# A change to a kernel

A Trainium2 kernel in Tile. Each change is traced through the code before it is run; then its result is given, and at the end why.

## The inputs

From the reference program:

~~~python
D_MODEL = 2048
BATCH = 1
SEQ = 512
DEPTH = 1
DEC_BATCH = 1
DEC_SEQ = 64
PAST_LEN = 1024
CHUNK = 64
N_META = 16
EPS = 1e-6
GLA_HEADS = 4
GLA_DK = D_MODEL // 16
GLA_DV = D_MODEL // 8
GLA_RANK = 16
GLA_TAU = 16.0
GLA_BLOCK = CHUNK
SB_HEAD_DIM = 128
SB_HEADS = D_MODEL // 256
SB_Q_BLOCK = 128
GLA_QK = GLA_HEADS * GLA_DK
GLA_V = GLA_HEADS * GLA_DV
SB_W = SB_HEADS * SB_HEAD_DIM
IN_SIZES = (GLA_QK, GLA_QK, GLA_V, GLA_V, GLA_RANK, SB_W, SB_W, SB_W, SB_W, D_MODEL, D_MODEL)
IN_SPLITS = tuple(int(s) for s in np.cumsum(IN_SIZES)[:-1])
IN_COLS = int(sum(IN_SIZES))
kernel_name = "gla_stickbreak_hybrid_stream_step"
_first_inputs = setup_inputs
_narrow_inputs = setup_inputs
_drawn_inputs = setup_inputs
def setup_inputs(seed: int = 0) -> dict:
    key = jax.random.key(seed)
    ks = jax.random.split(key, 16)
    f32 = jnp.float32
    nrm = lambda k, shape, scale: jax.random.normal(k, shape, f32) * scale
    return {
        "x_prompt": nrm(ks[0], (BATCH, SEQ, D_MODEL), 1.0),
        "x_sample": nrm(ks[1], (DEC_BATCH, DEC_SEQ, D_MODEL), 1.0),
        "cache_sb_k": nrm(ks[2], (DEPTH, DEC_BATCH, PAST_LEN, SB_HEADS, SB_HEAD_DIM), 1.0),
        "cache_sb_v": nrm(ks[3], (DEPTH, DEC_BATCH, PAST_LEN, SB_HEADS, SB_HEAD_DIM), 1.0),
        "state_gla": nrm(ks[4], (DEPTH, DEC_BATCH, GLA_HEADS, GLA_DK, GLA_DV), 1.0),
        "meta_tokens": nrm(ks[5], (N_META, D_MODEL), 1.0),
        "pre_gain": 1.0 + nrm(ks[6], (DEPTH, D_MODEL), 0.01),
        "w_in": nrm(ks[7], (DEPTH, D_MODEL, IN_COLS), D_MODEL ** -0.5),
        "w_a2": nrm(ks[8], (DEPTH, GLA_RANK, GLA_QK), GLA_RANK ** -0.5),
        "b_a": nrm(ks[9], (DEPTH, GLA_QK), 0.01),
        "gla_gain": 1.0 + nrm(ks[10], (DEPTH, GLA_HEADS, GLA_DV), 0.01),
        "w_up_gla": nrm(ks[11], (DEPTH, GLA_V, D_MODEL), GLA_V ** -0.5),
        "w_up_sb": nrm(ks[12], (DEPTH, SB_W, D_MODEL), SB_W ** -0.5),
        "w_o": nrm(ks[13], (DEPTH, D_MODEL, D_MODEL), D_MODEL ** -0.5),
        "post_gain": 1.0 + nrm(ks[14], (DEPTH, D_MODEL), 0.01),
    }
def setup_inputs(seed=0):
    import zlib
    import numpy as np
    out = dict(_first_inputs(seed))
    spreads = {}
    factors = {}
    for name, (base, spread) in spreads.items():
        noise = np.random.default_rng([zlib.crc32(name.encode()), seed]).standard_normal(out[name].shape)
        drawn = base * np.exp(spread * noise) if base else spread * noise
        out[name] = __import__('jax').numpy.asarray(drawn.astype(out[name].dtype))
    for name, factor in factors.items():
        out[name] = (out[name] * factor).astype(out[name].dtype)
    return out
def setup_inputs(seed=0):
    out = dict(_narrow_inputs(seed))
    wider = {'pre_gain': 4.35, 'b_a': 12.0, 'gla_gain': 11.1, 'post_gain': 8.85}
    for name, times in wider.items():
        mean = out[name].mean()
        out[name] = (mean + times * (out[name] - mean)).astype(out[name].dtype)
    return out
def setup_inputs(seed=0):
    import zlib
    import numpy as np
    out = dict(_drawn_inputs(seed))
    spreads = {}
    factors = {}
    for name, (base, spread) in spreads.items():
        noise = np.random.default_rng([zlib.crc32(name.encode()), seed]).standard_normal(out[name].shape)
        drawn = base * np.exp(spread * noise) if base else spread * noise
        out[name] = __import__('jax').numpy.asarray(drawn.astype(out[name].dtype))
    for name, factor in factors.items():
        out[name] = (out[name] * factor).astype(out[name].dtype)
    return out
~~~

## The kernel

This version passes the check below. Parts that the changes do not touch are left out, as marked.

~~~python
from contextlib import ExitStack
import numpy as np
import concourse.bass as bass
import concourse.tile as tile
from concourse import mybir
from concourse._compat import with_exitstack
F32 = mybir.dt.float32
F32R = mybir.dt.float32r
BF16 = mybir.dt.bfloat16
I32 = mybir.dt.int32
AF = mybir.ActivationFunctionType
ALU = mybir.AluOpType
PSUM = bass.MemoryType.PSUM
P = 128
D = 2048
SEQ, META, DEC, PAST = 512, 16, 64, 1024
TP = META + SEQ
T = TP + DEC
TO = T - META
GH, DK, DV = 4, 128, 256
SH, SD = 8, 128
KT = D // P
EPS = 1e-6
# ... lines 24 to 28 left out
HW = T // 2
GC = 640
def constants():
    i = np.arange(P)
    ident = np.eye(P)
# ... lines 34 to 36 left out
    for h in LEVELS:
        t = np.array([b * 2 * h + h + j for b in range(P // (2 * h)) for j in range(h)])
        ok = (i[:, None] // (2 * h) == t[None, :] // (2 * h)) & (i[:, None] % (2 * h) < h)
        lev.append(ok.astype(float))
    lev.append(np.eye(P))
    reset = np.ones(GC)
    reset[[0, 128, 256, 384, 512, 576]] = 0.0
    reset = np.broadcast_to(reset, (P, GC))
    return np.ascontiguousarray(np.concatenate([ident, tri, neg] + lev + [reset], axis=1).astype(np.float32))
BLK = 7
# ... lines 47 to 56 stand in the diff
            n *= x
        if eng == "pe":
            if name == "transpose":
                return 0.11
            dt = ins[0].dtype
            return max(0.215, n * 1.67e-3) if dt == F32 else max(0.11, n * 0.42e-3)
        if eng == "act":
# ... lines 64 to 67 left out
    def note(self, eng, name, args, kw):
        aps = [x for x in list(args) + list(kw.values()) if isinstance(x, bass.AP)]
        out = kw["out"] if "out" in kw else args[0]
        ins = [x for x in aps if x is not out]
        names = [x.tensor.name for x in ins]
        if "dma" in name:
# ... lines 74 to 84 stand in the diff
        start = self.free.get(eng, 0.0)
        for x in names + [out.tensor.name]:
            start = max(start, self.ready.get(x, 0.0) + (0.0 if eng == "pe" and x == out.tensor.name else 0.1))
        end = start + self.cost(eng, name, out, ins)
# ... lines 89 to 95 stand in the diff
            {"gen": gen, "ready": self.last, "cond": None, "eng": None, "wait": False, "slack": slack, "lead": lead}
        )
    def due(self, e):
        return max(e["ready"] + e["slack"], self.free.get(e["eng"], 0.0)) - e["lead"]
    def run(self):
        while self.streams:
            able = []
            for e in self.streams:
                if e["cond"] and not e["cond"]():
                    e["wait"] = True
                    continue
                if e["wait"]:
                    e["ready"], e["wait"] = max(e["ready"], self.last), False
# ... lines 109 to 115 stand in the diff
                e["cond"], e["eng"] = x
                e["ready"], e["wait"] = self.last, False
            except StopIteration:
# ... lines 119 to 121 left out
        self.plan, self.key, self.engine = plan, key, engine
# ... lines 123 to 133 left out
def hybrid_step_kernel(ctx: ExitStack, tc: tile.TileContext, a, o):
    nc = tc.nc
    plan = Plan()
    sync, act, dve, pool, pe = (
        Engine(plan, key, e)
        for key, e in (("sp", nc.sync), ("act", nc.scalar), ("dve", nc.vector), ("pool", nc.gpsimd), ("pe", nc.tensor))
    )
    class Region:
        def __init__(self, name, side="left", space=None):
            kw = {"side": side} if space is None else {"side": side, "space": space}
            self.guard = tc.tile_pool(name=name, bufs=1, reuse_waits="tile", **kw)
            self.pool = self.guard.__enter__()
            self.held = {}
        def tile(self, shape, dtype, name, tag=None, bufs=1):
            x = self.pool.tile(shape, dtype, name=name, tag=tag or name, bufs=bufs)
# ... lines 149 to 155 stand in the diff
    ms = tc.manual_schedule()
    ms.__enter__()
    act.preload_act_table_set("natural_log_exp_and_others")
    cst = Region("cst")
    ident = cst.tile([P, P], F32, "ident")
    sync.dma_start(out=ident, in_=a["consts"][:, 0:P])
    one = cst.tile([P, 1], F32, "one")
    dve.memset(one, 1.0)
    rawp = Region("rawp")
    pools = {}
    class Banks:
# ... lines 167 to 171 left out
        def take(self, box, key):
            i = min(self.idle, key=lambda x: self.when[x])
            self.idle.remove(i)
            box[key] = self.region.tile([P, 512], F32, f"b{i}")
            box[key, "i"] = i
            plan.ready[box[key].tensor.name] = self.when[i]
        def get(self, box, key):
            yield (lambda: self.quota > 0), "pe"
            self.quota -= 1
            self.take(box, key)
        def spare(self):
            return len(self.idle) - self.quota
        def put(self, box, key):
            i = box[key, "i"]
            self.idle.append(i)
            self.when[i] = plan.last
# ... lines 188 to 190 left out
    banks = Banks(8, 4)
    scratch = {}
    def dram(key, cols, rows=P):
        scratch[key] = tc.dram_tile([rows, cols], F32, name="d_" + "_".join(map(str, key)))
        return scratch[key]
    def load(out, src):
        sync.dma_start(out=out, in_=src)
        plan.last = max(plan.last, plan.ready[out.tensor.name])
    loads, units, preps, split_at = [], [], [], []
    state = {"load": 0, "prep": 0, "loads": 0, "hi": 0, "conv": 0, "pe": 0}
    queue, slower = [], []
    def next_load():
        if state["load"] < state["loads"]:
            loads[state["load"]]()
            state["load"] += 1
    def after(eng, f, line=queue):
        line.append((plan.last, eng, f))
    def raw_tile():
        return rawp.tile([P, 8, 2 * P], F32, "raw", bufs=3)
    def add_load(box, key, src, c0, k0):
        def f():
            box[key] = raw_tile()
            sync.dma_start(
                out=box[key],
                in_=src[k0 * P : (k0 + 8) * P, c0 : c0 + 2 * P].rearrange("(k p) c -> p k c", p=P),
            )
        loads.append(f)
    def convert():
        while state["hi"] < len(units):
            i = state["hi"]
            u = units[i]
            yield lambda: i < state["pe"] + 4 and state["prep"] >= u["prep"] and u["loaded"]()
            src = u["src"]()
            plan.last = max(plan.last, plan.ready[src.tensor.name])
            yield "act"
            u["hi"] = pools["ring"].tile([P, 4, P], F32R, "whi", bufs=4)
            u["lo"] = pools["ring"].tile([P, 4, P], F32R, "wlo", bufs=4)
            act.copy(u["hi"], src)
            state["hi"] += 1
    def remain():
        while state["conv"] < len(units):
            yield lambda: state["hi"] > state["conv"]
            u = units[state["conv"]]
            plan.last = plan.ready[u["hi"].tensor.name]
            yield "dve"
            dve.tensor_sub(u["lo"], u["src"](), u["hi"].bitcast(F32))
            split_at.append(plan.last)
            if u["post"]:
                u["post"]()
            state["conv"] += 1
    def combine():
        while state["prep"] < len(preps):
            when, u, f = preps[state["prep"]]
            yield lambda: when() and state["conv"] >= u
            t = max(plan.ready[x.tensor.name] for x in f(None))
            plan.last = max(t, split_at[u - 1] if u else 0.0)
            yield "pool"
            plan.free["pool"] = max(plan.free.get("pool", 0.0), plan.last)
            f(pool)
            state["prep"] += 1
    def multiply():
        while state["pe"] < len(units):
            u = units[state["pe"]]
            yield (lambda: state["conv"] > state["pe"] and banks.spare() >= u["banks"] and u["need"]()), "pe"
            u["mm"](u["hi"], u["lo"])
            state["pe"] += 1
    def follow(line):
        while True:
# ... lines 259 to 265 stand in the diff
    def passes(bank, hi, lo, xhi, xlo, first, last):
        for n, (w, x) in enumerate(((hi, xhi), (hi, xlo), (lo, xhi))):
            pe.matmul(bank, w, x, start=first and n == 0, stop=last and n == 2, skip_group_check=True)
    def strassen(src, c0, kh, blocks, n, put, need=None, hooks={}):
        box = {}
# ... lines 271 to 279 left out
        u0, p0, kq = len(units), len(preps), kh // 4
        def loaded(x="b"):
# ... lines 282 to 295 left out
        for name, blk in PRODUCTS:
            for q in range(kh // 4):
                def get(name=name, q=q):
                    return source(name)[:, q * 4 : q * 4 + 4]
                def mm(hi, lo, name=name, blk=blk, q=q):
                    if q == 0 and name not in ONTO:
                        banks.take(box, name)
                    if q == 0 and name in hooks:
                        hooks[name]()
                    bank = box[ONTO.get(name, name)][:, :n]
                    for k in range(4):
                        xhi, xlo = blocks(blk, q * 4 + k)
                        passes(
                            bank, hi[:, k], lo[:, k], xhi, xlo,
                            q == 0 and k == 0 and name not in ONTO, q == kh // 4 - 1 and k == 3,
                        )
                    if q == kh // 4 - 1:
                        done(name, bank)
                def ready(name=name, blk=blk):
                    first = {"W12": "W11", "S4": "S2"}.get(name)
                    return (first is None or (first, "out") in box) and (need is None or need(blk))
                last = q == kh // 4 - 1
                post = next_load if last and (name == "S4" or (name == "S2" and kh == 8)) else None
# ... lines 319 to 323 left out
                box[key] = pools["ev"].tile([P, HW], F32, key)[:, :n]
# ... lines 325 to 348 left out
    hp = Region("hp")
# ... lines 350 to 352 left out
    for blk in range(BLK):
# ... lines 354 to 356 left out
    def in_pair(c0, keys, kind):
        wide = kind == "wide"
        n, x0 = (HW, 0) if wide else (TO // 2, 8)
        outs = {}
        def put(ct, half, f, last):
            if ct not in outs:
                outs[ct] = pools["ev"].tile([P, T], F32, "out", bufs=3)
            t = outs[ct]
            if wide:
                pieces = ((8 * half, 0, 8), (META + 288 * half, 8, HW))
            else:
                pieces = ((288 * half, 0, 288),)
            for d, s0, s1 in pieces:
                f(t[:, d : d + s1 - s0], slice(s0, s1))
            if last:
                done(ct)
        def done(ct):
            cols = T if wide else TO
            t = outs.pop(ct)[:, :cols]
            d = dram(keys[ct], cols)
            def store():
                sync.dma_start(out=d, in_=t)
                saved.add(keys[ct])
            if kind == "silu":
                for c in range(0, TO, TO // 2):
                    silu(t[:, c : c + TO // 2], store if c else None)
            elif kind == "query":
                after("act", lambda: (act.mul(t, t, SD**-0.5), store()))
            else:
                store()
        def silu(x, then):
            e = []
            def size():
                e.append(pools["ev"].tile([P, TO // 2], F32, "e"))
                dve.scalar_tensor_tensor(e[0], x, -1.0, x, op0=ALU.mult, op1=ALU.min)
            def mul():
                pool.tensor_mul(x, x, e[0])
                if then:
                    then()
# ... lines 396 to 407 left out
        before = list(pairs[-2:])
        pairs.append(keys)
        def need(blk):
# ... lines 411 to 432 left out
    def rsqrt(r, v, t):
        act.activation(r, v, AF.Ln)
        act.activation(r, r, AF.Exp, scale=-0.5)
        dve.tensor_mul(t, r, r)
# ... lines 437 to 443 stand in the diff
        ((0, 128, xp[120:248]),),
        ((0, 40, xp[248:288]), (64, 40, xs_[24:64])),
# ... lines 446 to 460 stand in the diff
    next_load()
# ... lines 462 to 483 stand in the diff
    banks.take(box, "gr1")
    banks.take(box, "gr2")
    gr1, gr2 = box["gr1"], box["gr2"]
    def put(k, blk, src):
        hi, lo = (x[:, k] for x in h[blk])
        act.copy(hi, src)
        dve.tensor_sub(lo, src, hi.bitcast(F32))
    def sums(k, x11, x12, x21, x22, t2):
        for blk, src in ((T1, x11), (T2, t2), (T3, x12), (T4, x21)):
            put(k, blk, src)
        for kt, bank, blk in ((k, gr1, H11), (k + 8, gr1, H21), (k, gr2, H11), (k, gr2, T1), (k + 8, gr2, H22)):
# ... lines 495 to 499 left out
    for k in range(8):
        base = st.tile([P, 4, HW], F32, "base", bufs=2)
        x11, x21, x22, x12 = (base[:, i] for i in range(4))
        for kt, first, second in ((k, x11, x12), (k + 8, x21, x22)):
            banks.take(box, "t1")
# ... lines 505 to 516 stand in the diff
            banks.put(box, "t1")
            banks.put(box, "t2")
        for blk, src in ((H11, x11), (H21, x21), (H22, x22)):
            put(k, blk, src)
        t2 = st.tile([P, HW], F32, "t2", bufs=2)
        pool.tensor_sub(x11, x12, x11)
# ... lines 523 to 533 left out
    grs = pools["ev"].tile([P, T], F32, "out", bufs=3)[:16]
# ... lines 535 to 537 left out
    banks.put(box, "gr1")
    banks.put(box, "gr2")
    d_gr = dram(("gr",), T, 16)
    sync.dma_start(out=d_gr, in_=grs)
    made = set()
    opnd = {}
# ... lines 544 to 549 stand in the diff
            f(outs[ct][:, half * halves : half * halves + halves], slice(0, halves))
            if last:
                done(2 * p + ct, outs.pop(ct), got[ct])
# ... lines 553 to 570 stand in the diff
        def f():
            dve.tensor_mul(t, t, s)
            sync.dma_start(out=d, in_=t)
            made.update(((x, c) for x in ("gated", "stored")))
        after("dve", f, slower)
    m_tiles = {}
    def m_part(c, x, t0, n):
        at = (2 * (c % 2) + x) * TO + t0
        return m_tiles[c // 2][:, at : at + n]
    def done_sb(c, t, s):
        s, yg = s
        def f():
            dve.tensor_mul(t, t, s)
            after("pool", g, slower)
        def g():
            pool.tensor_add(t, t, yg)
            made.add(("gated", KT + c))
            after("act", hi, slower)
        def hi():
            if c // 2 not in m_tiles:
                m_tiles[c // 2] = block(M_TAGS[c // 2])
            act.copy(m_part(c, 0, 0, TO), t)
            after("dve", lo, slower)
        def lo():
# ... lines 595 to 601 stand in the diff
    for p in range(8):
        up_pair(a["w_up_gla"][0], p, "og", done_gla)
    n_gla = len(units)
# ... lines 605 to 655 stand in the diff
        gr = r.tile([16, T], F32, "gr")
        reset = r.tile([P, GC], F32, "reset")
        sync.dma_start(out=wa2, in_=a["w_a2"][0])
        sync.dma_start(out=reset, in_=a["consts"][:, 3 * P + 512 : 3 * P + 512 + GC])
        load(gr, d_gr)
        yield
        box = {}
        for hh in range(GH):
# ... lines 664 to 690 left out
        st = gst[hh]
# ... lines 692 to 701 left out
        act.activation(x, x, AF.Exp, scale=sc16)
# ... lines 703 to 707 left out
        plan.last = max(plan.last, plan.free["pool"])
        box = {}
# ... lines 710 to 718 left out
        sc = st["sc"][:, :w].rearrange("p (c b s h) -> p c b s h", c=n, s=2, h=h)[:, :, :, 1, :]
# ... lines 720 to 731 left out
        st = gst[hh]
        k, q, sc = st["k"], st["q"], st["sc"]
        box = {}
# ... lines 735 to 748 left out
        for hh in range(GH):
# ... lines 750 to 756 left out
        box = {}
# ... lines 758 to 768 left out
    def tokens(t, src, skip=0):
# ... lines 770 to 775 left out
        st = gst[hh] = {}
# ... lines 777 to 783 left out
    def gla_head(hh):
        r = bg["r"]
        if hh not in gst:
            yield lambda: ("gq", hh) in saved and ("gk", hh) in saved
            gla_fetch(hh)
        st = gst[hh]
        k, cs, q = st["k"], st["cs"], st["q"]
        plan.last = max(plan.last, st["at"])
        sc = st["sc"] = r.tile([P, GC], F32, "sc")
# ... lines 793 to 801 left out
        act.activation(ec, cs, AF.Exp, scale=sc16)
        for lo, hi, n in ((0, 512, 128), (512, GC, 64)):
# ... lines 804 to 808 left out
        end = r.tile([P, 6], F32, "end")
        act.activation(kd, kd, AF.Exp, scale=sc16)
# ... lines 811 to 816 left out
        plan.last = t
        qe = q
# ... lines 819 to 823 left out
        at = plan.last
        plan.last = t
        yield from turned(kd, CHUNKS, kn, "act")
        st["v1"] = r.tile([P, GC], F32, "x1")
        st["vn1"] = r.tile([P, 5, P], F32, "v1")
        tokens(st["v1"], scratch["gv", 2 * hh + 1])
        plan.last = max(t, at)
        yield
        gdone.add(("v1", hh))
# ... lines 833 to 841 stand in the diff
                yield from turned(v0, CHUNKS, vn, "dve")
            else:
                vn = st["vn1"]
                yield lambda: ("vn1", hh) in gdone
            def rows(c):
                return (slice(0, P), c) if c < 4 else (slice(64 * (c - 4), 64 * (c - 3)), 4)
# ... lines 848 to 860 left out
            yield from banks.get(box, "c")
            ob, b2, b3 = box["o"], box["b"], box["c"]
            pe.matmul(b3[:, :P], kn[rows(5)], vn[rows(5)], start=True, stop=True)
            for c in range(6):
                nt = P if c < 4 else META if c == 4 else 64
                lo = c * P if c < 5 else 576
# ... lines 867 to 873 stand in the diff
            act.copy(ot[:, : 512 - META], ob[:, META:])
# ... lines 875 to 889 stand in the diff
        if all((x, hh + 1) in saved for x in ("gk", "gq")):
            gla_fetch(hh + 1)
        plan.last = t
        sq = [r.tile([P, GC], F32, "v1")[:, :TO], q[:, :TO]]
        yield "act"
        act.activation(sq[0], o_t[0][:, :TO], AF.Square)
# ... lines 896 to 906 left out
        rs, v = sq
        act.activation(rs, v, AF.Ln)
        yield "act"
        act.activation(rs, rs, AF.Exp, scale=-0.5)
# ... lines 911 to 915 left out
        dve.scalar_tensor_tensor(rs, v, 1.5, rs, op0=ALU.add, op1=ALU.mult)
# ... lines 917 to 920 left out
        plan.last = max(plan.last, at)
# ... lines 922 to 930 left out
    ORDER = "DEABC"
# ... lines 932 to 995 left out
        box = {}
# ... lines 997 to 1019 left out
        st = sst[i]
# ... lines 1021 to 1024 left out
        def mm(at, n, w, x, stop=True):
            pe.matmul(z[:, at : at + n], w, x, start=fresh[0], stop=stop, skip_group_check=True)
            fresh[0] = False
# ... lines 1028 to 1048 left out
        def add(x, c0, n, y, d0):
            pool.tensor_add(L[x][:, c0 : c0 + n], L[x][:, c0 : c0 + n], L[y][:, d0 : d0 + n])
# ... lines 1051 to 1063 left out
        st = sst[i]
# ... lines 1065 to 1083 left out
        st = sst[i]
        w = st["w" + which]
        vn = st["vn"] if which in "ABC" else None
        first = [which == "A"]
        def mm(out, at, n, v, x):
            pe.matmul(out[:, at : at + n], v, x, start=first[0], stop=False, skip_group_check=True)
            first[0] = False
# ... lines 1091 to 1103 left out
    def sb_chain(i, which):
        r = bg["r"]
        n = SPANS[which]
        at = ORDER.index(which)
# ... lines 1108 to 1113 left out
        st = sst[i]
# ... lines 1115 to 1122 left out
        act.activation(t, t, AF.Exp, scale=-1.0)
# ... lines 1124 to 1129 left out
        hi = r.tile([P, 512], F32R, "h")[:, :n]
        lo = r.tile([P, 512], F32R, f"t{seq % 2}")[:, :n]
# ... lines 1132 to 1153 left out
        if which == "E":
            yield "act"
            st["os"] = r.tile([P, DEC], F32, "os")
# ... lines 1157 to 1163 left out
            dve.tensor_mul(y[:, SEQ:], st["os"], y[:, SEQ:])
# ... lines 1165 to 1169 left out
    def split(key, blk, src, tags):
        tag = tags[blk]
        free = n_in - 14 + LAST_USE[tag[:2]] if key == "og" else n_in
        yield (lambda: state["pe"] >= free), "act"
        t = block(tag)
        hi, lo = opnd[key, blk] = [t[:, x * 1152 : (x + 1) * 1152].rearrange("p (k t) -> p k t", k=4) for x in range(2)]
        act.copy(hi, src)
        yield "dve"
        dve.tensor_sub(lo, src, hi.bitcast(F32))
        if key == "og":
# ... lines 1180 to 1205 stand in the diff
        bg["lmask"] = r.tile([P, 512], F32, "lmask")
        bg["ones"] = r.tile([P, P], F32, "ones")
        pool.memset(bg["ones"], 1.0)
        load(bg["lmask"], a["consts"][:, 3 * P : 3 * P + 512])
        yield
        plan.add(gla_side(), SLACK)
        for hh in range(GH):
# ... lines 1213 to 1219 left out
        c2 = r.tile([P, 512], F32, "t0")[:, : 2 * P].rearrange("p (a b) -> p a b", a=2)
# ... lines 1221 to 1225 left out
        dve.tensor_copy(bg["ident_b"], ident)
        for g in (sb_small(), sb_pre(), sb_past(), sb_chains(0), sb_chains(1)):
            plan.add(g, SLACK)
# ... lines 1229 to 1314 stand in the diff
    "cache_sb_v": (1, 1, PAST, SH, SD), "state_gla": (1, 1, GH, DK, DV), "meta_tokens": (META, D),
    "pre_gain": (1, D), "w_in": (1, D, 11280), "w_a2": (1, 16, 512), "b_a": (1, 512), "gla_gain": (1, GH, DV),
    "w_up_gla": (1, 1024, D), "w_up_sb": (1, 1024, D), "w_o": (1, D, D), "post_gain": (1, D),
}
_OUTS = {
    "y_p": (1, SEQ, D), "y_s": (1, DEC, D), "k_p": (1, 1, TP, SH, SD), "v_p": (1, 1, TP, SH, SD),
    "gla_p": (1, 1, GH, DK, DV), "k_s": (1, 1, DEC, SH, SD), "v_s": (1, 1, DEC, SH, SD), "gla_s": (1, 1, GH, DK, DV),
}
def kernel(**inputs):
# ... lines 1324 to 1326 left out
    arrays, ins, outs = {}, {}, {}
# ... lines 1328 to 1330 left out
    for name, arr in arrays.items():
        ins[name[3:]] = nc.dram_tensor(name, arr.shape, mybir.dt.from_np(arr.dtype), kind="ExternalInput").ap()
    for name, shape in _OUTS.items():
        outs[name] = nc.dram_tensor(f"out_{name}", shape, F32, kind="ExternalOutput").ap()
# ... lines 1335 to 1338 left out
~~~

## The check

Each version is built for the chip and then run in the instruction-level simulator with its race detector on. The run must end, and the outputs must be finite and agree with the reference within bounds. A version can fail by a data race, a semaphore race, a deadlock, NaN or inf, wrong values, a read of memory that it has not written, or a refusal by the build. The simulator fills memory that was never written with NaN and refuses most reads of bytes that still belong to an earlier tile. Tile gives a tile its slot at its first write; tiles of one tag take their slots in the order in which the code first writes them, while other ready work may be reordered; a deadlock over slots is found when the kernel is built.

## Change 1, to the kernel above

~~~diff
--- before.py
+++ after.py
@@ -47,10 +47,11 @@
 H11, H21, H22, T1, T2, T3, T4 = range(7)
 PRODUCTS = (("W11", H11), ("W22", T4), ("S3", T3), ("S1", T1), ("S2", T2), ("W12", H21), ("S4", H22))
 ONTO = {"W12": "W11", "S4": "S1"}
-SLACK = 0.2
+SLACK = 0.5
 class Plan:
     def __init__(self):
         self.free, self.ready, self.used, self.last, self.streams = {}, {}, {}, 0.0, []
+        self.base, self.now = {}, 0.0
     def cost(self, eng, name, out, ins):
         n = 1
         for x in out.shape[1:]:
@@ -74,11 +75,11 @@
             size = 4.0
             for x in out.shape:
                 size *= x
-            start = max([self.last, self.free.get(eng, 0.0)] + [self.ready.get(x, 0.0) for x in names + [out.tensor.name]])
+            start = max([self.now, self.free.get(eng, 0.0)] + [self.ready.get(x, 0.0) for x in names] + [self.base.get(out.tensor.name, 0.0)])
             self.free[eng] = start + 0.5
             self.free["dma"] = max(self.free.get("dma", 0.0), start + 1.9) + size / 350e3
             end = self.free["dma"] + 1.8
-            self.ready[out.tensor.name] = end
+            self.ready[out.tensor.name] = max(self.ready.get(out.tensor.name, 0.0), end)
             for x in names:
                 self.used[x] = max(self.used.get(x, 0.0), end)
             return
@@ -89,7 +90,7 @@
         self.free[eng] = end
         for x in names + [out.tensor.name]:
             self.used[x] = max(self.used.get(x, 0.0), end)
-        self.ready[out.tensor.name] = end
+        self.ready[out.tensor.name] = self.base[out.tensor.name] = end
         self.last = end
     def add(self, gen, slack=0.0, lead=0.0):
         self.streams.append(
@@ -109,7 +110,7 @@
                 able.append(e)
             assert able, "streams wait for each other"
             e = min(able, key=self.due)
-            self.last = e["ready"]
+            self.last = self.now = e["ready"]
             try:
                 x = next(e["gen"])
                 x = x if isinstance(x, tuple) else (x, None) if callable(x) else (None, x)
@@ -149,7 +150,7 @@
             held = self.held.setdefault(tag or name, [])
             held.append(x.tensor.name)
             if len(held) > bufs:
-                plan.ready[held[-1]] = plan.used.get(held[-1 - bufs], 0.0) + 0.1
+                plan.ready[held[-1]] = plan.base[held[-1]] = plan.used.get(held[-1 - bufs], 0.0) + 0.1
             return x
         def close(self):
             self.guard.__exit__(None, None, None)
@@ -259,7 +260,7 @@
             yield lambda: bool(line) or state["pe"] == len(units)
             if not line:
                 return
-            t, eng, f = line.pop(0)
+            t, eng, f = line.pop(min(range(len(line)), key=lambda i: line[i][0]))
             plan.last = t
             yield eng
             f()
@@ -437,7 +438,7 @@
         dve.scalar_tensor_tensor(t, t, -0.5, v, op0=ALU.mult, op1=ALU.mult)
         dve.scalar_tensor_tensor(r, t, 1.5, r, op0=ALU.add, op1=ALU.mult)
     st = Region("st", "right")
-    xt = st.tile([P, 5, D], F32, "xt")
+    xt = [st.tile([P, D], F32, f"xt{i}") for i in range(5)]
     xp, xs_ = a["x_prompt"][0], a["x_sample"][0]
     parts = (
         ((0, 8, a["meta_tokens"][0:8]), (8, 120, xp[0:120])),
@@ -446,15 +447,20 @@
         ((0, 8, a["meta_tokens"][8:16]), (8, 120, xp[288:408])),
         ((0, 104, xp[408:512]), (104, 24, xs_[0:24])),
     )
-    pool.memset(xt[32:64, 2], 0.0)
+    pool.memset(xt[2][32:64], 0.0)
+    pool.memset(xt[2][96:128], 0.0)
     for i in range(5):
         for r0, n, src in parts[i]:
-            (sync if i % 2 == 0 else act).dma_start(out=xt[r0 : r0 + n, i], in_=src)
+            (sync if i % 2 == 0 else act).dma_start(out=xt[i][r0 : r0 + n], in_=src)
     wgr = raw_tile().rearrange("p a b -> p (a b)")[:, : KT * 16].rearrange("p (k c) -> p k c", c=16)
     sync.dma_start(out=wgr, in_=a["w_in"][0][:, C_GR : C_GR + 16].rearrange("(k p) c -> p k c", p=P))
     gainT = cst.tile([P, KT], F32, "gainT")
+    ggain = cst.tile([P, GH, 2], F32, "ggain")
+    nba = cst.tile([P, GH], F32, "nba")
     with nc.allow_non_contiguous_dma(reason="small"):
         act.dma_start(out=gainT, in_=a["pre_gain"][0].rearrange("(k p) -> p k", p=P))
+        sync.dma_start(out=nba, in_=a["b_a"][0].rearrange("(h p) -> p h", p=P))
+        sync.dma_start(out=ggain, in_=a["gla_gain"][0].rearrange("h (j p) -> p h j", p=P))
     gr_w = rawp.tile([P, 8, 2 * P], F32R, "raw", bufs=3).rearrange("p a b -> p (a b)")
     gr_hi = gr_w[:, : KT * 16].rearrange("p (k c) -> p k c", c=16)
     gr_lo = gr_w[:, KT * 16 : 2 * KT * 16].rearrange("p (k c) -> p k c", c=16)
@@ -462,22 +468,32 @@
     box = {}
     ss = cst.tile([P, 5, 4], F32, "ss")
     sv = cst.tile([P, 3, 5], F32, "sv")
-    for i in (1, 0, 3, 2, 4):
-        r = slice(0, P if i != 2 else 104)
+    def squares(i, split):
         for j in range(4):
-            x = xt[r, i, j * 512 : (j + 1) * 512]
+            x = xt[i][:, j * 512 : (j + 1) * 512]
             banks.take(box, "j")
-            if j < 3:
-                act.activation(box["j"][r], x, AF.Square, accum_out=ss[r, i, j : j + 1])
+            if j < split:
+                act.activation(box["j"], x, AF.Square, accum_out=ss[:, i, j : j + 1])
             else:
-                dve.tensor_mul(box["j"][r], x, x)
-                dve.reduce_sum(ss[r, i, j : j + 1], box["j"][r], axis=mybir.AxisListType.X)
+                dve.tensor_mul(box["j"], x, x)
+                dve.reduce_sum(ss[:, i, j : j + 1], box["j"], axis=mybir.AxisListType.X)
             banks.put(box, "j")
-        v, t, rs = (sv[r, j, i : i + 1] for j in range(3))
-        dve.reduce_sum(v, ss[r, i], axis=mybir.AxisListType.X)
+    def scale(i, n):
+        v, t, rs = (sv[:, j, i : i + n] for j in range(3))
+        dve.reduce_sum(v, ss[:, i : i + n], axis=mybir.AxisListType.X)
         dve.tensor_scalar(v, v, 1.0 / D, EPS, op0=ALU.mult, op1=ALU.add)
         rsqrt(rs, v, t)
-        dve.tensor_scalar(xt[r, i], xt[r, i], rs, None, op0=ALU.mult)
+        for x in range(n):
+            dve.tensor_scalar(xt[i + x], xt[i + x], rs[:, x : x + 1], None, op0=ALU.mult)
+    squares(1, 4)
+    squares(0, 4)
+    squares(3, 4)
+    scale(0, 2)
+    squares(2, 4)
+    squares(4, 3)
+    scale(2, 2)
+    scale(4, 1)
+    dve.tensor_scalar(nba, nba, -1.0, None, op0=ALU.mult)
     act.copy(gr_hi, wgr)
     dve.tensor_sub(gr_lo, wgr, gr_hi.bitcast(F32))
     next_load()
@@ -505,12 +521,12 @@
             banks.take(box, "t2")
             b1, b2 = box["t1"], box["t2"]
             c = slice(kt * P, (kt + 1) * P)
-            pe.transpose(b1[:, 0:128], xt[:, 0, c], ident)
-            pe.transpose(b1[:, 128:256], xt[:, 1, c], ident)
-            pe.transpose(b1[:, 256:296], xt[0:40, 2, c], ident[0:40, 0:40])
-            pe.transpose(b2[:, 0:128], xt[:, 3, c], ident)
-            pe.transpose(b2[:, 128:256], xt[:, 4, c], ident)
-            pe.transpose(b2[:, 256:296], xt[64:104, 2, c], ident[64:104, 64:104])
+            pe.transpose(b1[:, 0:128], xt[0][:, c], ident)
+            pe.transpose(b1[:, 128:256], xt[1][:, c], ident)
+            pe.transpose(b1[:, 256:296], xt[2][0:40, c], ident[0:40, 0:40])
+            pe.transpose(b2[:, 0:128], xt[3][:, c], ident)
+            pe.transpose(b2[:, 128:256], xt[4][:, c], ident)
+            pe.transpose(b2[:, 256:296], xt[2][64:104, c], ident[64:104, 64:104])
             g = gainT[:, kt : kt + 1]
             act.mul(first, b1[:, :HW], g)
             dve.tensor_scalar(second, b2[:, :HW], g, None, op0=ALU.mult)
@@ -544,6 +560,7 @@
     halves = TO // 2
     def up_pair(src, p, key, done):
         outs, got = {}, {}
+        depth = 2 if key == "og" else 4
         def put(ct, half, f, last):
             if ct not in outs:
                 outs[ct] = pools["ev"].tile([P, T], F32, "out", bufs=3)[:, :TO]
@@ -553,18 +570,21 @@
         def blocks(blk, k):
             return [x[:, k] for x in opnd[key, blk]]
         def fetch(ct):
-            got[ct] = pools["gate"].tile([P, TO], F32, "gate", bufs=2)
+            got[ct] = pools[key].tile([P, TO], F32, "gate", bufs=depth)
             sync.dma_start(out=got[ct], in_=scratch["mg" if key == "og" else "ms", 2 * p + ct])
             t = plan.ready[got[ct].tensor.name]
             slower.append((t, "act", lambda x=got[ct]: act.activation(x, x, AF.Sigmoid)))
             if key == "os":
-                yg = pools["yg"].tile([P, TO], F32, "yg", bufs=2)
+                yg = pools[key].tile([P, TO], F32, "yg", bufs=depth)
                 sync.dma_start(out=yg, in_=scratch["yg", 2 * p + ct])
                 got[ct] = got[ct], yg
         def need(blk):
-            x, c = {H11: ("gated", -1), T1: ("gated", -2), T4: ("stored", -4), H21: ("stored", -1)}.get(blk, ("", -3 * KT))
+            x, c = {
+                H11: ("gated", 1 - depth), T1: ("gated", -depth), T4: ("stored", -4), H21: ("stored", -1)
+            }.get(blk, ("", -3 * KT))
+            first = KT if key == "os" and x == "gated" else 0
             c += 2 * p + (KT if key == "os" else 0)
-            return (key, blk) in made and (c < 0 or (x, c) in made)
+            return (key, blk) in made and (c < first or (x, c) in made)
         strassen(src, 2 * p * P, 4, blocks, halves, put, need, {"W11": lambda: fetch(1), "S1": lambda: fetch(0)})
     def done_gla(c, t, s):
         d = dram(("yg", c), TO)
@@ -595,7 +615,7 @@
             dve.tensor_sub(m_part(c, 1, 0, TO), t, m_part(c, 0, 0, TO).bitcast(F32))
             made.update((("m", c), ("stored", KT + c)))
         after("dve", f, slower)
-    OG_TAGS = {H11: "h0h", H22: "h0l", T2: "h6h", T3: "h6l", T1: "h5h", H21: "h5l", T4: "h3h"}
+    OG_TAGS = {H11: "h0h", H21: "h0l", T4: "h6h", T3: "h6l", T1: "h5h", T2: "h5l", H22: "h3h"}
     OS_TAGS = {H11: "h3l", H22: "h4h", T2: "h4l", T3: "h1h", T1: "h1l", H21: "h2h", T4: "h2l"}
     M_TAGS = list(OG_TAGS.values()) + [OS_TAGS[H11]]
     LAST_USE = {f"h{blk}": 2 * i + 2 for i, (_, blk) in enumerate(PRODUCTS)}
@@ -605,51 +625,46 @@
     for p in range(8):
         up_pair(a["w_up_sb"][0], p, "os", done_sb)
     n_up = len(units)
-    def wo_pair(p, evac):
+    wo = {}
+    PARTS = ((0, 256), (256, TO - 256))
+    def wo_pair(p, groups):
         box = {}
         add_load(box, "a", a["w_o"][0], 2 * p * P, 0)
         add_load(box, "b", a["w_o"][0], 2 * p * P, 8)
-        for ct in range(2):
-            for kh in range(2):
-                for q in range(2):
-                    def get(ct=ct, kh=kh, q=q):
-                        return box["ab"[kh]][:, q * 4 : q * 4 + 4, ct * P : (ct + 1) * P]
-                    def mm(hi, lo, ct=ct, kh=kh, q=q):
-                        if kh == 0 and q == 0:
-                            banks.take(box, 0)
-                            banks.take(box, 1)
+        for parts in groups:
+            for ct in range(2):
+                for kq in range(4):
+                    def get(ct=ct, kq=kq):
+                        return box["ab"[kq // 2]][:, kq % 2 * 4 : kq % 2 * 4 + 4, ct * P : (ct + 1) * P]
+                    def mm(hi, lo, ct=ct, kq=kq, parts=parts):
+                        if kq == 0:
+                            for s in parts:
+                                banks.take(box, s)
                         for k in range(4):
-                            kt = kh * 8 + q * 4 + k
-                            for s in range(2):
+                            kt = kq * 4 + k
+                            for s in parts:
+                                t0, n = PARTS[s]
                                 passes(
-                                    box[s][:, :halves], hi[:, k], lo[:, k],
-                                    m_part(kt, 0, s * halves, halves), m_part(kt, 1, s * halves, halves),
+                                    box[s][:, :n], hi[:, k], lo[:, k], m_part(kt, 0, t0, n), m_part(kt, 1, t0, n),
                                     kt == 0, kt == KT - 1,
                                 )
-                        if kh == 1 and q == 1:
-                            evac(2 * p + ct, box)
+                        if kq == 3:
+                            wo["evac"](2 * p + ct, dict(box), parts)
                     units.append(
                         {
-                            "src": get, "mm": mm, "post": next_load if ct == 1 and q == 1 else None, "prep": 0,
-                            "banks": 2 if kh == 0 and q == 0 else 0,
-                            "loaded": lambda kh=kh: "ab"[kh] in box,
-                            "need": lambda kh=kh, q=q: all(("m", kh * 8 + q * 4 + k) in made for k in range(4)),
+                            "src": get, "mm": mm, "prep": 0, "banks": len(parts) if kq == 0 else 0,
+                            "post": next_load if parts == groups[-1] and ct == 1 and kq % 2 else None,
+                            "loaded": lambda kq=kq: "ab"[kq // 2] in box,
+                            "need": lambda kq=kq: all(("m", kq * 4 + k) in made for k in range(4)),
                         }
                     )
-    wo = {}
     for p in range(8):
-        wo_pair(p, lambda c, box: wo["evac"](c, dict(box)))
+        wo_pair(p, ((0, 1),) if p < 7 else ((1,), (0,)))
     state["loads"] = len(loads)
     bg = {}
     gdone = set()
     gst = {}
     sc16 = -1.0 / 16.0
-    ggain = cst.tile([P, GH, 2], F32, "ggain")
-    nba = cst.tile([P, GH], F32, "nba")
-    with nc.allow_non_contiguous_dma(reason="small"):
-        sync.dma_start(out=nba, in_=a["b_a"][0].rearrange("(h p) -> p h", p=P))
-        sync.dma_start(out=ggain, in_=a["gla_gain"][0].rearrange("h (j p) -> p h j", p=P))
-    dve.tensor_scalar(nba, nba, -1.0, None, op0=ALU.mult)
     def decays():
         r = Region("bgd", "right")
         wa2 = r.tile([16, 512], F32, "wa2")
@@ -833,9 +848,10 @@
         o_t = []
         box = {}
         for j in range(2):
-            s = r.tile([P, 6, P], F32, "s")
+            s = r.tile([P, 5, P], F32, "s")
+            s5 = r.tile([P, P], F32, "s5")
             t = plan.last
-            load(s[:, 5], a["state_gla"][0, 0, hh][:, j * P : (j + 1) * P])
+            load(s5, a["state_gla"][0, 0, hh][:, j * P : (j + 1) * P])
             plan.last = t
             if j == 0:
                 vn = r.tile([P, 5, P], F32, "cs")
@@ -867,7 +883,7 @@
                 dst = ob[:, lo : lo + nt] if c < 4 else b2[:, P : P + META] if c == 4 else b3[:, P : P + 64]
                 pe.matmul(dst, vn[rows(c)], sc[rows(c)[0], lo : lo + nt], start=True, stop=c == 0, skip_group_check=True)
                 if c:
-                    pe.matmul(dst, s[:, c if c == 5 else c - 1], qe[:, lo : lo + nt], start=False, stop=True, skip_group_check=True)
+                    pe.matmul(dst, s5 if c == 5 else s[:, c - 1], qe[:, lo : lo + nt], start=False, stop=True, skip_group_check=True)
             yield "act"
             ot = r.tile([P, GC], F32, f"x{j}")
             o_t.append(ot)
@@ -875,15 +891,15 @@
             act.copy(ot[:, 512 - META : 512], b2[:, P : P + META])
             act.copy(ot[:, 512:TO], b3[:, P : P + 64])
             t = plan.last
-            dve.scalar_tensor_tensor(s[:, 5], s[:, 5], end[:, 5:6], b3[:, :P], op0=ALU.mult, op1=ALU.add)
-            sync.dma_start(out=o["gla_s"][0, 0, hh][:, j * P : (j + 1) * P], in_=s[:, 5])
+            dve.scalar_tensor_tensor(s5, s5, end[:, 5:6], b3[:, :P], op0=ALU.mult, op1=ALU.add)
+            sync.dma_start(out=o["gla_s"][0, 0, hh][:, j * P : (j + 1) * P], in_=s5)
             for key in "obc":
                 banks.back(box, key)
             plan.last = t
             yield
         yield lambda: all(("gz", 2 * hh + j) in saved for j in range(2))
         t = plan.last
-        for j, (tag, n) in enumerate((("sc", GC), ("s", 768))):
+        for j, (tag, n) in enumerate((("sc", GC), ("s", GC))):
             st["gz", j] = r.tile([P, n], F32, tag)[:, :TO]
             load(st["gz", j], scratch["gz", 2 * hh + j])
         at = plan.last
@@ -1180,26 +1196,22 @@
             made.add((key, blk))
     def operands(key, tags):
         x = pools["stage"].tile([P, 8, TO], F32, "stage")
+        t3 = pools["stage"].tile([P, 4, halves], F32, "t3")
         for c in range(8):
             load(x[:, c], scratch[key, c])
-        n = halves
-        x11, x12, x21, x22 = x[:, 0:4, :n], x[:, 0:4, n:], x[:, 4:8, :n], x[:, 4:8, n:]
+        x11, x12, x21, x22 = (x[:, i : i + 4, j : j + halves] for i in (0, 4) for j in (0, halves))
+        yield "pool"
+        pool.tensor_sub(t3, x22, x12)
+        yield "pool"
+        pool.tensor_sub(x12, x12, x11)
         yield from split(key, H11, x11, tags)
-        yield from split(key, H22, x22, tags)
-        pool.tensor_sub(x11, x12, x11)
-        yield "pool"
-        pool.tensor_sub(x12, x22, x12)
-        t = plan.last
         yield "dve"
-        dve.tensor_sub(x22, x22, x11)
-        yield from split(key, T2, x22, tags)
-        plan.last = max(plan.last, t)
-        yield from split(key, T3, x12, tags)
-        yield from split(key, T1, x11, tags)
+        dve.tensor_sub(x11, x22, x12)
         yield from split(key, H21, x21, tags)
         yield "dve"
-        dve.tensor_sub(x21, x21, x22)
-        yield from split(key, T4, x21, tags)
+        dve.tensor_sub(x21, x21, x11)
+        for blk, src in ((T4, x21), (T3, t3), (T1, x12), (T2, x11), (H22, x22)):
+            yield from split(key, blk, src, tags)
     def background():
         yield from decays()
         r = bg["r"] = Region("bgg", "right")
@@ -1229,86 +1241,97 @@
         yield lambda: ("head", SH - 1) in sdone
         r.close()
         act.preload_act_table_set("sigmoid_and_others")
-        pools["gate"] = Region("gate", "right")
+        pools["og"] = Region("og", "right")
         pools["stage"] = Region("stage", "right")
         yield from operands("og", OG_TAGS)
         yield from operands("os", OS_TAGS)
         pools["stage"].close()
-        pools["yg"] = Region("yg", "right")
+        pools["os"] = Region("os", "right")
         made.update(("os", blk) for blk in range(BLK))
     rows = [(i * P, min(P, TO - i * P)) for i in range(5)]
+    tiles = ((0, 1), (2, 3, 4))
     spare = [OS_TAGS[x] for x in (H22, T2, T3, T1, H21, T4)]
-    yo, xr, last = [], [], {}
+    yo, xr, last, done = [], {}, {}, set()
     def last_tiles():
-        for key in ("yg", "gate", "ev"):
+        act.preload_act_table_set("natural_log_exp_and_others")
+        for key in ("os", "og", "ev"):
             pools[key].close()
         tl = pools["tl"] = Region("tl", "right")
         last["gain"] = tl.tile([P, D], F32, "pgain")
         sync.dma_start(out=last["gain"], in_=a["post_gain"][0:1, :].to_broadcast([P, D]))
         yo.extend(hp.tile([P, D], F32, f"yo{i}", tag=spare[i]) for i in range(5))
-        xr.extend([hp.tile([P, D], F32, "xr0", tag=spare[5])] + [tl.tile([P, D], F32, f"xr{i}") for i in (1, 2)])
-        for i in range(3):
-            fetch_x(i)
+        fetch_x(2, hp.tile([P, D], F32, "xr2", tag=spare[5]))
+        for i in (3, 4, 0):
+            fetch_x(i, tl.tile([P, D], F32, f"xr{i}"))
         last["ssq"] = tl.tile([P, 5, KT], F32, "ssq")
         dve.memset(last["ssq"], 0.0)
         last["junk"] = tl.tile([P, P], BF16, "junk")
-    def fetch_x(i):
-        src = a["x_prompt"][0, i * P : (i + 1) * P] if i < 4 else a["x_sample"][0]
-        sync.dma_start(out=xr[i][: rows[i][1]], in_=src)
-    def wo_evac(c, held):
+        last["rs"] = tl.tile([P, 3, 5], F32, "rs")
+    def fetch_x(i, t):
+        xr[i] = t
+        sync.dma_start(out=t[: rows[i][1]], in_=a["x_prompt"][0, i * P : (i + 1) * P] if i < 4 else a["x_sample"][0])
+    def wo_evac(c, held, parts):
         def f():
             if not yo:
                 last_tiles()
-            t = pools["tl"].tile([P, 2, halves], F32, "yt", bufs=2)
-            act.copy(t[:, 0], held[0][:, :halves])
-            dve.tensor_copy(t[:, 1], held[1][:, :halves])
-            banks.put(held, 0)
-            banks.put(held, 1)
-            after("pe", lambda: turn(t.rearrange("p a b -> p (a b)")))
+            t = pools["tl"].tile([P, TO], F32, "yt", bufs=2)
+            for s in parts:
+                t0, n = PARTS[s]
+                (act.copy if s == 0 else dve.tensor_copy)(t[:, t0 : t0 + n], held[s][:, :n])
+                banks.put(held, s)
+            after("pe", lambda: turn(t))
         def turn(t):
-            b = {}
-            banks.take(b, 0)
-            banks.take(b, 1)
-            src = []
-            for i, (t0, n) in enumerate(rows):
-                src.append(b[0][:, i * P : (i + 1) * P] if i < 4 else b[1][:64, :P])
-                pe.transpose(src[i], t[:, t0 : t0 + n], ident)
+            b, src = {}, {}
+            for s in parts:
+                banks.take(b, s)
+                for i in tiles[s]:
+                    t0, n = rows[i]
+                    src[i] = b[s][:n, t0 - PARTS[s][0] : t0 - PARTS[s][0] + P]
+                    pe.transpose(src[i], t[:, t0 : t0 + n], ident)
             after("dve", lambda: finish(b, src))
         def finish(b, src):
             cols = slice(c * P, (c + 1) * P)
-            for i, (t0, n) in enumerate(rows):
-                dve.tensor_mul(yo[i][:n, cols], src[i], last["gain"][:n, cols])
-                act.activation(last["junk"][:n], src[i], AF.Square, accum_out=last["ssq"][:n, i, c : c + 1])
-            banks.put(b, 0)
-            banks.put(b, 1)
+            for i, x in src.items():
+                n = rows[i][1]
+                dve.tensor_mul(yo[i][:n, cols], x, last["gain"][:n, cols])
+                act.activation(last["junk"][:n], x, AF.Square, accum_out=last["ssq"][:n, i, c : c + 1])
+            for s in parts:
+                banks.put(b, s)
+                done.add((c, s))
+                if all((x, s) in done for x in range(KT)):
+                    after("dve", lambda s=s: scales(s), slower)
         after("act", f)
+    def scales(s):
+        if 1 not in xr:
+            fetch_x(1, raw_tile().rearrange("p a b -> p (a b)"))
+        i, n = tiles[s][0], len(tiles[s])
+        r, v, t = (last["rs"][:, j, i : i + n] for j in range(3))
+        dve.reduce_sum(r, last["ssq"][:, i : i + n], axis=mybir.AxisListType.X)
+        dve.tensor_scalar(v, r, 1.0 / D, EPS, op0=ALU.mult, op1=ALU.add)
+        rsqrt(r, v, t)
+        for j in range(2):
+            for i in tiles[s]:
+                after("act" if j == 0 and i in (1, 2) else "dve", lambda i=i, j=j: output(i, j), slower)
+    def output(i, j):
+        n = rows[i][1]
+        c = slice(j * (D // 2), (j + 1) * (D // 2))
+        y, x, scale = yo[i][:n, c], xr[i][:n, c], last["rs"][:n, 0, i : i + 1]
+        if j == 0 and i in (1, 2):
+            act.mul(y, y, scale)
+            pool.tensor_add(y, y, x)
+        else:
+            dve.scalar_tensor_tensor(y, y, scale, x, op0=ALU.mult, op1=ALU.add)
+        dst = o["y_p"][0, i * P : (i + 1) * P] if i < 4 else o["y_s"][0]
+        (sync if i % 2 else act).dma_start(out=dst[:, c], in_=y)
     wo["evac"] = wo_evac
-    for g, lead in ((convert(), 0.2), (remain(), 0.2), (combine(), 0.2), (multiply(), -0.01), (follow(queue), 0.3), (follow(slower), 0.0)):
+    for g, lead in ((convert(), 0.4), (remain(), 0), (combine(), 0), (multiply(), -0.01), (follow(queue), -0.2), (follow(slower), 0.2)):
         plan.add(g, lead=lead)
     plan.add(background(), SLACK)
     plan.run()
-    for i in (3, 4):
-        xr.append(raw_tile().rearrange("p a b -> p (a b)"))
-        fetch_x(i)
-    act.preload_act_table_set("natural_log_exp_and_others")
-    tl = pools["tl"]
-    rs = tl.tile([P, 3, 5], F32, "rs")
-    dve.reduce_sum(rs[:, 0], last["ssq"], axis=mybir.AxisListType.X)
-    dve.tensor_scalar(rs[:, 1], rs[:, 0], 1.0 / D, EPS, op0=ALU.mult, op1=ALU.add)
-    rsqrt(rs[:, 0], rs[:, 1], rs[:, 2])
-    for j in range(2):
-        for i, (t0, n) in enumerate(rows):
-            c = slice(j * (D // 2), (j + 1) * (D // 2))
-            y, x, scale = yo[i][:n, c], xr[i][:n, c], rs[:n, 0, i : i + 1]
-            if (i + j) % 3 == 2:
-                act.mul(y, y, scale)
-                pool.tensor_add(y, y, x)
-            else:
-                dve.scalar_tensor_tensor(y, y, scale, x, op0=ALU.mult, op1=ALU.add)
-            dst = o["y_p"][0, i * P : (i + 1) * P] if i < 4 else o["y_s"][0]
-            (sync if i % 2 else act).dma_start(out=dst[:, c], in_=yo[i][:n, c])
+    while slower:
+        slower.pop(0)[2]()
     ms.__exit__(None, None, None)
-    for r in (banks.region, tl, pools["ring"], hp, rawp, cst):
+    for r in (banks.region, pools["tl"], pools["ring"], hp, rawp, cst):
         r.close()
 _INS = {
     "x_prompt": (1, SEQ, D), "x_sample": (1, DEC, D), "cache_sb_k": (1, 1, PAST, SH, SD),
~~~

### Trace

1. Hunks in order.
- SLACK 0.5. `Plan` gains `base` and `now`, and the DMA start estimate and `run` use them. is estimates only: these set issue order and which idle bank `take` picks.
- `follow` pops the entry with the smallest time instead of index 0.
- `xt` becomes five [128,2048] tiles. A second memset covers `xt[2][96:128]`. `ggain` and `nba` load earlier.
- `squares` and `scale` replace the per-tile norm loop; the transposes follow the new tiles.
- `up_pair` uses depth 2 or 4, regions `og` and `os`, and a new `need`.
- OG_TAGS is permuted. `wo_pair` works by parts of 256 and 320 columns, with the last pair split in two groups.
- `s` shrinks to 5x128, with a new tag `s5`. `operands` is reordered with a `t3` tile.
- The tail has new `last_tiles`, `scales`, `output` and a drain of `slower`.

2. `xt[2]`: `squares` now reads all 128 rows. Who writes them? DMAs write 0:40 and 64:104, memsets 32:64 and 96:128. The union is 0:128. The overlaps 32:40 and 96:104 are memset first and DMA second in program order, so Tile orders them. The other tiles have 8+120, 128, 8+120 and 104+24 = 128 rows.

3. `scale(0,2)` follows squares(1), (0), (3). It reduces `ss[:,0:2]` ([P,2,4]) to `sv[:,0,0:2]`. `scale(2,2)` needs squares 3 and 2, both issued. `scale(4,1)` follows squares(4,3), whose j=3 is written by DVE. A zero row gives v = EPS, so Ln and Exp stay finite. `rs[:, x:x+1]` is the third slice of `sv`, filled by `rsqrt`. The DVE square has two SBUF inputs and a full fp32 PSUM output, which is legal.

4. `nba` is written by its DMA before `dve.tensor_scalar(nba, nba, -1.0...)`, once only, since the old copy is removed.

5. `up_pair` slots. For og, bufs 2: the allocation order is ct1(p), then ct0(p). ct1(p) reuses c = 2p-1, and H11 waits ("gated", -1). ct0(p) reuses 2p-2, and T1 waits -2. For os, bufs 4: the reuse is 2p-3 and 2p-4, and the waits are 1-4 and -4 plus 16. At p=1, c = 15 < `first` = 16, so the wait is skipped; that slot is fresh. At p=2, c = 17 = KT+1, made by `g` of done_sb(1). The counts match.

6. Does the new `pop(min(...))` let `f` (multiply by the gate) run before the sigmoid on that gate? Formerly FIFO excluded it. The sigmoid's time is the DMA's estimated end: 1.9 + 0.84 + 1.8, about 4.5 us after the fetch, or near 7.5 behind a 1 MiB weight load. Each product is 12 matmuls of about 0.12 us, or 1.45 us. ct1 finishes after S2: five products, 7.2 us plus evacuation. ct0 is fetched at S1 and finishes after S4: four products, 5.8 us plus evacuation. The ct0 case is close on time alone.

7. However, `follow` removes the entry before `yield eng`, so a popped sigmoid cannot be overtaken. Around S1 the sigmoid of ct1 runs about 1 to 3 us later. The line then holds the ct0 sigmoid, which is popped about 3 us before `f` of ct0 is appended. Overtaking needs both a backlog and a late DMA estimate. No printed guard forbids it, so this stays a residual risk rather than a finding.

8. `slower` and `queue` with min: `silu` owns a single-slot `e`. Its step enqueueing is in lines left out. Equal times keep list order, because `min` returns the first, and later chains likely carry an equal or later `plan.last`. For `yt` (bufs 2), a normal `wo` column takes about 11.6 us of PE time, and the turn is issued well before a third tile.

9. OG_TAGS and `split`: the order is H11, H21 (h0, LAST_USE 2), T4, T3 (h6, 4), T1, T2 (h5, 6), H22 (h3, 8). It is monotone, and each split waits on `state["pe"] >= free`. M_TAGS keeps the same eight tags in the same order. Its last tag, h3l, holds os H11, whose last use W11 of pair 7 precedes done_sb(15) and done_sb(14).

10. `operands` algebra: t3 = x22-x12; x12 becomes x12-x11 = T1; H11 is split before x11 becomes x22-T1 = T2; H21 is split before x21 becomes x21-T2 = T4. The final splits read x21, t3, x12, x11 and x22 for T4, T3, T1, T2 and H22. These are the same values as before.

11. `s5`: the load, matmul c=5, update and store all use it. `s[:, c-1]` for c 1..4 stays in 0..3. `r.tile([P, GC], ..., "s")` is 640 = 5x128. The bytes are 2560+512 = 3072, equal to the old tile.

12. `wo_pair`: pairs 0 to 6 use groups ((0,1),); pair 7 uses (1,) for both ct, then (0,). `dict(box)` freezes the bank before ct1 retakes key 1. Start is kt==0 per bank and stop is kt==15; 320 columns fit one bank. `next_load` fires at ct 1, kq 1 and 3 of the last group, as before.

13. `turn`: part 0 places tiles 0 and 1 at columns 0 and 128. Part 1 places tiles 2, 3, 4 at 0, 128, 256, with row 4 as [64,128]. All are inside the bank. `multiply` leaves the quota of four idle banks for these takes.

14. `scales(s)` runs once per part, when 16 columns are done. Part 1 ends first and fetches `xr[1]` into a raw tile. With bufs 3 its slot is that of pair 6 "b", already converted, while pair 7's a and b keep theirs. xr 2, 3, 4 and 0 were fetched in `last_tiles`. `ssq` was memset, so rows 64:128 of tile 4 are written.

15. If `follow(slower)` has returned before the last `scales`, `while slower: slower.pop(0)[2]()` runs it and the outputs it appends. In `output`, the Pool add has SBUF operands only, and the store follows the update of its own half.

16. Regions: the right stack above `ring` is ev, og, os and closes in reverse. Stage grows by 4608 bytes to 23040, but opens after `bgg` is closed. `tl` is about 8192+24576+4608+0.7K, near 38 KB, replacing ev + og (4608) + os (18432). The totals of `bgg` and `ev` are in lines left out, so no sum can be formed.

17. Slots, algebra, bank indices and row coverage all close on printed lines. The riskiest new behaviour is the time-ordered pop against the sigmoid, held by the early pop in `follow`. The riskiest new read is rows 104:128 of `xt[2]`, closed by `pool.memset(xt[2][96:128], 0.0)`. The forecast is a pass, with some doubt left for issue order and space.

Verdict before the run: it passes the check (chance of passing: 76 in 100).

### Result

The version deadlocked.

~~~text
DeadlockException: Deadlock detected!
Tile yt_19444 (needed by I-19445, InstTensorCopy from kernel.py::129) is waiting for a slot of tag 'yt' (without tag= or offset=, a tile's tag is its name) of pool 'tl' (bufs=2); all of that tag's slots are held by yt_19439, yt_19442.
If the tiles on a line above must be live at the same time, raise bufs= for their tag or give some of them another tag.
  line 1358, in kernel: with tile.TileContext(nc) as tc:
~~~

## Trying a fix

Tag `yt` has two slots, held by yt_19439 and yt_19442; the copy I-19445 needs a third. The numbers leave two instructions after the first tile, one after the second: likely columns 13, 14 and 15, the last two with part 1 alone. A queued `turn` is due at `free["pe"]` plus 0.2, `multiply` at plus 0.01, so the change from lead 0.3 to -0.2 lets multiplication overtake it. Four spare banks admit 2 + 1 + 1, so three `f` entries gather behind `turn` of column 12, and the split of pair 7 makes that three columns. Then every `f` runs before the new turns, although only a turn's transposes free a slot. A repair can emit the oldest turn before a third `yt`; doing it in `f` holds for any queue order and keeps the leads.

~~~diff
--- before.py
+++ after.py
@@ -1253,4 +1253,5 @@
     spare = [OS_TAGS[x] for x in (H22, T2, T3, T1, H21, T4)]
     yo, xr, last, done = [], {}, {}, set()
+    yts = []
     def last_tiles():
         act.preload_act_table_set("natural_log_exp_and_others")
@@ -1275,4 +1276,6 @@
             if not yo:
                 last_tiles()
+            if len(yts) == 2:
+                yts.pop(0)()
             t = pools["tl"].tile([P, TO], F32, "yt", bufs=2)
             for s in parts:
@@ -1280,5 +1283,6 @@
                 (act.copy if s == 0 else dve.tensor_copy)(t[:, t0 : t0 + n], held[s][:, :n])
                 banks.put(held, s)
-            after("pe", lambda: turn(t))
+            yts.append(lambda: turn(t))
+            after("pe", lambda: yts and yts.pop(0)())
         def turn(t):
             b, src = {}, {}
~~~

At most two `yt` tiles can now await their transposes, so a third always finds a slot whose last reader is already emitted. Each queue entry turns the oldest waiting tile, or does nothing if a forced turn left none. No space is added. In the recounted case an early turn finds five idle banks and takes two. What remains is an empty `idle` list in another order, or a fault in the rest of this large change that the deadlock hid. Chance of passing: 77 in 100.

The patched version gave wrong values.

~~~text
output 0 (1, 512, 2048): relative error 2.501e-01 (under 2e-2 is asked for); farthest at (0, 219, 162): 2.9894602298736572 for 0.893176257610321
output 1 (1, 64, 2048): relative error 2.532e-01 (under 2e-2 is asked for); farthest at (0, 40, 2008): 2.0886542797088623 for 0.2930218577384949
output 2 (1, 1, 528, 8, 128): relative error 5.848e-07 (under 2e-2 is asked for); farthest at (0, 0, 369, 6, 60): 0.7231159210205078 for 0.7231199145317078
output 3 (1, 1, 528, 8, 128): relative error 5.834e-07 (under 2e-2 is asked for); farthest at (0, 0, 429, 0, 60): -0.46205711364746094 for -0.4620612859725952
output 4 (1, 1, 4, 128, 256): relative error 2.931e-06 (under 2e-2 is asked for); farthest at (0, 0, 0, 68, 255): 9.108081817626953 for 9.108168601989746
[cut]
~~~

### A second try, on top of the first

The deadlock is gone; a second fault that it hid shows. The printed lines on outputs 2, 3 and 4 are sound, outputs 0 and 1 are off by 2.501e-01 and 2.532e-01, the rest is cut. That fits one or a few column tiles wrong over all tokens, downstream of the projections. The printed place is the one step 6 named and step 7 left open: `follow` now pops by smallest time. A sigmoid's time is its gate's estimated DMA end, while `f` carries `plan.last` of its product. Under a late estimate `f` goes first, `dve.tensor_mul(t, t, s)` takes the raw gate, and the sigmoid comes too late; no race shows, since Tile follows that order. The run names no tile, so this is likely. A repair must put each sigmoid before its multiply, in `done_gla` and `done_sb`, keeping time order.

~~~diff
--- before.py
+++ after.py
@@ -559,4 +559,9 @@
     opnd = {}
     halves = TO // 2
+    raw_gates = set()
+    def gate_ready(x):
+        if x.tensor.name in raw_gates:
+            raw_gates.remove(x.tensor.name)
+            act.activation(x, x, AF.Sigmoid)
     def up_pair(src, p, key, done):
         outs, got = {}, {}
@@ -574,5 +579,6 @@
             sync.dma_start(out=got[ct], in_=scratch["mg" if key == "og" else "ms", 2 * p + ct])
             t = plan.ready[got[ct].tensor.name]
-            slower.append((t, "act", lambda x=got[ct]: act.activation(x, x, AF.Sigmoid)))
+            raw_gates.add(got[ct].tensor.name)
+            slower.append((t, "act", lambda x=got[ct]: gate_ready(x)))
             if key == "os":
                 yg = pools[key].tile([P, TO], F32, "yg", bufs=depth)
@@ -590,4 +596,5 @@
         d = dram(("yg", c), TO)
         def f():
+            gate_ready(s)
             dve.tensor_mul(t, t, s)
             sync.dma_start(out=d, in_=t)
@@ -601,4 +608,5 @@
         s, yg = s
         def f():
+            gate_ready(s)
             dve.tensor_mul(t, t, s)
             after("pool", g, slower)
~~~

Each gate gets its sigmoid exactly once, before the multiply in program order, whichever entry is popped first; Tile then orders the two engines. A leftover queue entry finds the name gone and does nothing. No tile or bank is added. The doubt is that the run does not name the wrong columns: another order swap in `queue`, or a left-out line, could give the same two wrong outputs, and the shifted schedule could expose another fault. Chance of passing: 77 in 100.

The patched version passed the check.

The second run confirms both patches together, though not on a chip. `gate_ready` changes the order only where a multiply finds its gate still raw, so the change from wrong values to a pass shows that at least one sigmoid came late; it does not say which column. The patch cures both faults and keeps the time-ordered pop and the leads. It gives up some freedom: a forced `turn` or sigmoid is issued inside another entry, outside its own engine's turn in the plan.

## Why change 1 failed

The rule that decides the deadlock is that of `tc.manual_schedule()`: each engine issues its instructions in the order in which the code writes them, so a copy that waits for a slot holds up everything written after it on its engine. A `yt` slot is freed only by the transposes of `turn`, so a third `f` written before the earlier `turn`s deadlocks as soon as the oldest `turn`, or PE work ahead of it, needs that copy or work behind it. Before the change, lead 0.3 put a waiting `turn` ahead of `multiply`, and every column took 2 of the 4 spare banks, so at most two columns could wait. `pop(0)` alone would not restore this: with three `f` waiting, an appended `turn` still comes last (not run).

The second fault has another rule. Tile orders accesses to one tile as the code writes them; it cannot know that a gate should pass through the sigmoid before it is multiplied. Formerly the line was first in, first out, and `fetch` appended the sigmoid before `f` existed. A pop by smallest time drops that guarantee wherever the DMA's estimated end is later than the stamp of `f`.

On a chip. The build stops while the instructions are being ordered, so no program exists and nothing reaches a chip.

The trace in hindsight. Step 8 went wrong: "the turn is issued well before a third tile". It used the 11.6 us of a two-part column and assumed the queue never backs up. Pair 7's parts need 48 matmuls of 0.134 or 0.11 us, about 6.5 or 5.3 us. Nor did it weigh that a popped `turn` waits for PE behind `multiply`.

Step 12 saw the groups `((1,), (0,))` but did not carry `"banks": len(parts)` into a count of unevacuated columns. Step 13 counted banks for `turn` but not `yt` slots, and step 17's claim that slots close is false.

Steps 6 and 7 named the second fault, a gate multiply ahead of its sigmoid, and then set it aside as "a residual risk rather than a finding". The wrong values of the first try, and the pass of the patched version, show that it was real. Step 7 is right that a popped sigmoid cannot be overtaken, but that does not help one still in the line. Step 6 had already noted that the ct0 case was close on time alone; estimated times cannot stand in for a guard. Step 17's statement that the early pop in `follow` holds the time-ordered pop is false for the same reason.

To carry over. When a change alters queue order, stream leads or banks per unit in a hand-ordered kernel, count how many producers of a tag can be queued at once and check that each tile's releasing step is written before the `bufs`-th producer after it. Where two queued steps touch one tile and only their place in the line ordered them, treat a pop by estimated time as a fault unless a guard forces the order or the stamps can be shown never to come in the other order.
